# A change to a kernel

A Trainium2 kernel in Tile for eight cores. Each change is traced through the code before it is run; then its result is given, and at the end why.

## The inputs

From the reference program:

~~~python
D_MODEL = 1024
BATCH = 1
SEQ = 2048
DEPTH = 1
MIX_WIDTH = 2 * D_MODEL
CHUNK = 128
GMLP_WIDTH = MIX_WIDTH // 2
GMLP_HEADS = 8
GMLP_HEAD_DIM = GMLP_WIDTH // GMLP_HEADS
SSD_WIDTH = MIX_WIDTH - GMLP_WIDTH
SSD_HEAD_DIM = 64
SSD_HEADS = SSD_WIDTH // SSD_HEAD_DIM
SSD_GROUPS = 4
HEADS_PER_GROUP = SSD_HEADS // SSD_GROUPS
D_STATE = 128
CONV_WIDTH = 4
CONV_DIM = SSD_WIDTH + 2 * SSD_GROUPS * D_STATE
IN_COLS = 3 * GMLP_WIDTH + SSD_WIDTH + CONV_DIM + SSD_HEADS
SPLITS = (GMLP_WIDTH, 2 * GMLP_WIDTH, 3 * GMLP_WIDTH,
          3 * GMLP_WIDTH + SSD_WIDTH, 3 * GMLP_WIDTH + SSD_WIDTH + CONV_DIM)
EPS = 1e-6
DT_MIN = 1e-3
DT_MAX = 1e-1
kernel_name = "hymba_gmlp_ssd_hybrid"
_first_inputs = setup_float32
_narrow_inputs = setup_float32
~~~

The reference program's inputs, by name, type and shape, before any split over the cores:

~~~text
x: bfloat16 [1, 2048, 1024]
pre_norm_w: bfloat16 [1, 1024]
w_in: bfloat16 [1, 1024, 6160]
gmlp_v_norm_w: bfloat16 [1, 1024]
gmlp_v_norm_b: bfloat16 [1, 1024]
gmlp_ws: bfloat16 [1, 8, 128, 128]
gmlp_bs: bfloat16 [1, 8, 128]
gmlp_norm_w: bfloat16 [1, 1024]
conv_w: bfloat16 [1, 4, 2048]
conv_b: bfloat16 [1, 2048]
dt_bias: bfloat16 [1, 16]
a_log: bfloat16 [1, 16]
d_skip: bfloat16 [1, 16]
ssd_norm_w: bfloat16 [1, 1024]
w_out: bfloat16 [1, 2048, 1024]
post_norm_w: bfloat16 [1, 1024]
~~~

## The kernel

This version passes the check below.

~~~python
import numpy as np
from concourse import mybir
import concourse.bass as bass
A = mybir.AluOpType
AF = mybir.ActivationFunctionType
BF = mybir.dt.bfloat16
F32 = mybir.dt.float32
X = mybir.AxisListType.X
P = 128
D = 1024
NCORE = 8
TOK = 256
HALO = 3
GROUP = [list(range(8))]
C_U, C_V, C_ZG, C_Z, C_X, C_DT = 0, 1024, 2048, 3072, 4096, 6144
EPS = 1e-6
def input_shard_spec():
    return {}
def kernel(tc, ins, outs):
    nc = tc.nc
    v, s, g, pe, sp = nc.vector, nc.scalar, nc.gpsimd, nc.tensor, nc.sync
    out = outs[0]
    x = ins["x"][0]
    w_in = ins["w_in"][0].rearrange("(k p) c -> p k c", p=P)
    w_out = ins["w_out"][0].rearrange("(k p) c -> p k c", p=P)
    pid = sp.partition_id()
    from contextlib import ExitStack
    with ExitStack() as es:
        cst = es.enter_context(tc.sbuf_pool(name="cst", bufs=1))
        wp = es.enter_context(tc.sbuf_pool(name="wp", bufs=1))
        wk = es.enter_context(tc.sbuf_pool(name="wk", bufs=2))
        pA = es.enter_context(tc.psum_pool(name="pA", bufs=8))
        every = [nc.dram_tensor(f"every{c}", [8, P, 1024], BF) for c in range(2)]
        def bank(dtype=F32):
            return pA.tile([P, 512 if dtype == F32 else 1024], dtype, name="bank", tag="bank")
        def t2k(name):
            return wk.tile([P, 1024], BF, name=name, tag="t2k", bufs=6)
        s.preload_act_table_set("natural_log_exp_and_others")
        xt = cst.tile([P, 2, D], BF, name="xt")
        xh = t2k("xh")
        hm = cst.tile([P, 1], F32, name="hm")
        mask_np = np.ones((8, HALO, 1), np.float32)
        mask_np[0] = 0.0
        htab = nc.inline_tensor(mask_np)
        for c in range(2):
            sp.dma_start(out=xt[:, c, :], in_=x[bass.ds(pid * TOK + c * P, P), :])
        sp.dma_start(out=xh[:HALO, :], in_=x[bass.ds((pid * TOK + 2048 - HALO) % 2048, HALO), :])
        sp.dma_start(out=hm[:HALO, :], in_=htab[bass.ds(pid, 1), :, :].rearrange("a p o -> (a p) o"))
        rows = cst.tile([P, P], BF, name="rows")
        s.dma_start(out=rows[80:88, :], in_=ins["pre_norm_w"][0].rearrange("(j p) -> j p", p=P))
        s.dma_start(out=rows[0:64, :], in_=ins["conv_w"][0].rearrange("k (j p) -> (k j) p", p=P))
        s.dma_start(out=rows[64:80, :], in_=ins["conv_b"][0].rearrange("(j p) -> j p", p=P))
        def wload(name, c0, pieces, slot=None):
            t = wp.tile([P, 8, 1024], BF, name=name, tag=slot or name)
            q = 1024 // pieces
            for i in range(pieces):
                sp.dma_start(out=t[:, :, i * q:(i + 1) * q], in_=w_in[:, :, c0 + i * q:c0 + (i + 1) * q])
            return t
        def brow(nm):
            t = cst.tile([P, 1024], BF, name="b_" + nm)
            sp.dma_start(out=t[:], in_=ins[nm].broadcast_to([P, 1024]))
            return t
        w_bc = wload("w_bc", C_X + 1024, 4)
        wdt = cst.tile([P, 8, 16], BF, name="wdt")
        sp.dma_start(out=wdt[:], in_=w_in[:, :, C_DT:C_DT + 16])
        sm = cst.tile([P, 3, 16], BF, name="sm")
        for i, nm in enumerate(("dt_bias", "a_log", "d_skip")):
            sp.dma_start(out=sm[:, i, :], in_=ins[nm].broadcast_to([P, 16]))
        w_xs = wload("w_xs", C_X, 2)
        w_v = wload("w_v", C_V, 2)
        wsr = cst.tile([P, 8, P], BF, name="wsr")
        sp.dma_start(out=wsr[:], in_=ins["gmlp_ws"][0].rearrange("h t s -> t h s"))
        w_z = wload("w_z", C_Z, 2, "w_bc")
        bsr = cst.tile([8, P], BF, name="bsr")
        sp.dma_start(out=bsr[:], in_=ins["gmlp_bs"][0])
        vw, vb = brow("gmlp_v_norm_w"), brow("gmlp_v_norm_b")
        w_zg = wload("w_zg", C_ZG, 2)
        w_u = wload("w_u", C_U, 2)
        sw = brow("ssd_norm_w")
        wo = [None, None]
        for hf in (1, 0):
            t = wp.tile([P, 8, 1024], BF, name=f"wo{hf}", tag=("w_v", "w_xs")[hf])
            for i in range(2):
                sp.dma_start(out=t[:, 4 * i:4 * i + 4, :], in_=w_out[:, 8 * hf + 4 * i:8 * hf + 4 * i + 4, :])
            wo[hf] = t
            if hf == 1:
                gw, pw = brow("gmlp_norm_w"), brow("post_norm_w")
        onesb = cst.tile([P, P], BF, name="onesb")
        ident = cst.tile([P, P], BF, name="ident")
        ones = cst.tile([P, P], F32, name="ones")
        U = cst.tile([P, P], F32, name="U")
        Ub = cst.tile([P, P], BF, name="Ub")
        Ls = cst.tile([P, P], F32, name="Ls")
        Lsb = cst.tile([P, P], BF, name="Lsb")
        nhalf = cst.tile([P, 1], F32, name="nhalf")
        epsc = cst.tile([P, 1], F32, name="epsc")
        wsrc = t2k("wsrc")
        v.memset(wsrc[:], 0.0)
        v.memset(epsc[:], EPS)
        v.memset(ones[:], 1.0)
        v.memset(nhalf[:], -0.5)
        g.memset(onesb[:], 1.0)
        g.affine_select(out=ident[:], in_=onesb[:], pattern=[[1, P]], compare_op=A.is_equal, fill=0.0, base=0, channel_multiplier=-1)
        for _ in range(16):
            ps = bank()
            pe.matmul(ps[:], lhsT=wsrc[:, 0:128], rhs=wsrc[:, 0:512], start=True, stop=True)
        g.affine_select(out=U[:], in_=ones[:], pattern=[[1, P]], compare_op=A.is_ge, fill=0.0, base=0, channel_multiplier=-1)
        g.affine_select(out=Ls[:], in_=ones[:], pattern=[[-1, P]], compare_op=A.is_gt, fill=0.0, base=0, channel_multiplier=1)
        g.affine_select(out=Ub[:], in_=onesb[:], pattern=[[1, P]], compare_op=A.is_ge, fill=0.0, base=0, channel_multiplier=-1)
        g.affine_select(out=Lsb[:], in_=onesb[:], pattern=[[-1, P]], compare_op=A.is_gt, fill=0.0, base=0, channel_multiplier=1)
        Ux = cst.tile([P, P, 16], BF, name="Ux")
        g.affine_select(out=Ux[:], in_=onesb[:, 0:16].unsqueeze(1).broadcast_to([P, P, 16]), pattern=[[1, P], [0, 16]], compare_op=A.is_ge, fill=0.0, base=0, channel_multiplier=-1)
        cps = bank(BF)
        pe.transpose(cps[:, 0:88], rows[:88, :], ident[:88, :88])
        cT = cst.tile([P, 88], F32, name="cT")
        v.tensor_copy(cT[:], cps[:, 0:88])
        cTb = cst.tile([P, 88], BF, name="cTb")
        v.tensor_copy(cTb[:], cps[:, 0:88])
        hT = cst.tile([P, 8, HALO + TOK], BF, name="hT")
        ssq = cst.tile([P, 4], F32, name="ssq")
        rst = cst.tile([P, 4], F32, name="rst")
        v.memset(ssq[:], 0.0)
        def rstd(dst, src, n):
            s.activation(dst, src, AF.Ln, bias=epsc[:dst.shape[0], :], scale=1.0 / n)
            s.activation(dst, dst, AF.Exp, scale=-0.5)
        def rms(src, np_, col, c0, n, mask=None):
            if mask is None:
                junk = t2k("junk")
                s.activation(junk[:np_, :], src, AF.Square, accum_out=ssq[:np_, col:col + 1])
            else:
                junk = t2k("junk")
                v.scalar_tensor_tensor(out=junk[:np_, :], in0=src, scalar=1.0, in1=src, op0=A.mult, op1=A.mult, accum_out=ssq[:np_, col:col + 1])
            rstd(rst[:np_, col:col + 1], ssq[:np_, col:col + 1], D)
            if mask is not None:
                v.tensor_tensor(out=rst[:np_, col:col + 1], in0=rst[:np_, col:col + 1], in1=mask, op=A.mult)
            xn = t2k("xn")
            v.tensor_scalar(out=xn[:np_, :], in0=src, scalar1=rst[:np_, col:col + 1], scalar2=None, op0=A.mult)
            ps = bank(BF)
            st = 4 if np_ < P else P
            for k in range(8):
                pe.transpose(ps[:, k * st:k * st + np_], xn[:np_, k * P:(k + 1) * P], ident[:np_, :np_])
            kd = 5 if np_ == P else 8
            v.tensor_tensor(out=hT[:, 0:kd, c0:c0 + n], in0=ps[:, 0:kd * st].rearrange("p (k t) -> p k t", k=kd)[:, :, 0:n],
                            in1=cTb[:, 80:80 + kd].unsqueeze(2).broadcast_to([P, kd, n]), op=A.mult)
            for k in range(kd, 8):
                s.activation(hT[:, k, c0:c0 + n], ps[:, k * st:k * st + n], AF.Copy, scale=cT[:, 80 + k:81 + k])
        rms(xh[:HALO, :], HALO, 2, 0, HALO, mask=hm[:HALO, :])
        rms(xt[:, 0, :], P, 0, HALO, P)
        rms(xt[:, 1, :], P, 1, HALO + P, P)
        def hc(k, c):
            return hT[:, k, HALO + c * P:HALO + (c + 1) * P]
        dps = bank()
        for c in range(2):
            for k in range(8):
                pe.matmul(dps[:, c * 16:(c + 1) * 16], lhsT=hc(k, c), rhs=wdt[:, k, :], start=k == 0, stop=k == 7)
        sm32 = cst.tile([P, 3, 16], F32, name="sm32")
        v.tensor_copy(sm32[:], sm[:])
        aneg = cst.tile([P, 16], F32, name="aneg")
        s.activation(aneg[:], sm32[:, 1, :], AF.Exp)
        dch = cst.tile([P, 8], BF, name="dch")
        v.tensor_copy(dch[0:64, :], sm[0:64, 2, :].rearrange("p (j e) -> p j e", e=2)[:, :, 0])
        v.tensor_copy(dch[64:128, :], sm[64:128, 2, :].rearrange("p (j e) -> p j e", e=2)[:, :, 1])
        dtr = cst.tile([P, 2, 16], F32, name="dtr")
        dta = cst.tile([P, 2, 16], F32, name="dta")
        dt = cst.tile([P, 2, 16], F32, name="dt")
        da = cst.tile([P, 2, 16], F32, name="da")
        dab = cst.tile([P, 2, 16], BF, name="dab")
        v.tensor_tensor(out=dtr[:], in0=dps[:, 0:32].rearrange("p (c h) -> p c h", c=2),
                        in1=sm32[:, 0, :].unsqueeze(1).broadcast_to([P, 2, 16]), op=A.add)
        v.scalar_tensor_tensor(out=dta[:], in0=dtr[:], scalar=-1.0, in1=dtr[:], op0=A.mult, op1=A.max)
        s.activation(dta[:], dta[:], AF.Exp, scale=-1.0)
        s.activation(dta[:], dta[:], AF.Ln, bias=1.0)
        v.scalar_tensor_tensor(out=dt[:], in0=dtr[:], scalar=0.0, in1=dta[:], op0=A.max, op1=A.add)
        v.scalar_tensor_tensor(out=da[:], in0=dt[:], scalar=-1.0, in1=aneg[:].unsqueeze(1).broadcast_to([P, 2, 16]), op0=A.mult, op1=A.mult)
        v.tensor_copy(dab[:], da[:])
        xbc = cst.tile([P, 16, TOK], BF, name="xbc")
        def xproj(wt, m):
            ps = bank()
            for k in range(8):
                pe.matmul(ps[:, 0:HALO + TOK], lhsT=wt[:, k, m * P:(m + 1) * P], rhs=hT[:, k, :], start=k == 0, stop=k == 7)
            return ps
        def silu_b(j, src):
            s.activation(xbc[:, j, :], src, AF.Silu, bias=cT[:, 64 + j:65 + j])
        def dve_raw(j0, wt, m0):
            raw = wk.tile([P, HALO + TOK, 4], BF, name="raw", bufs=3)
            for i in range(4):
                ps = xproj(wt, m0 + i)
                s.activation(raw[:, :, i], ps[:, 0:HALO + TOK], AF.Copy)
            return raw
        def dve_conv(raw, j0):
            acc = wk.tile([P, TOK, 4], BF, name="acc", tag="t2k", bufs=6)
            for k in range(4):
                tap = cTb[:, k * 16 + j0:k * 16 + j0 + 4].unsqueeze(1).broadcast_to([P, TOK, 4])
                if k == 0:
                    v.tensor_tensor(out=acc[:], in0=raw[:, k:k + TOK, :], in1=tap, op=A.mult)
                else:
                    tmp = wk.tile([P, TOK, 4], BF, name="tmp", tag="t2k", bufs=6)
                    v.tensor_tensor(out=tmp[:], in0=raw[:, k:k + TOK, :], in1=tap, op=A.mult)
                    v.tensor_tensor(out=acc[:], in0=acc[:], in1=tmp[:], op=A.add)
            for i in range(4):
                silu_b(j0 + i, acc[:, :, i])
        rawB = dve_raw(8, w_bc, 0)
        lps = bank()
        daf = da[:].rearrange("p c h -> p (c h)")
        pe.matmul(lps[:, 0:32], lhsT=Ls[:], rhs=daf, start=True, stop=True)
        pe.matmul(lps[:, 32:64], lhsT=U[:], rhs=daf, start=True, stop=True)
        pe.matmul(lps[:, 64:96], lhsT=ones[:], rhs=daf, start=True, stop=True)
        ex = cst.tile([P, 3, 2, 16], F32, name="ex")
        s.activation(ex[:].rearrange("p a c h -> p (a c h)"), lps[:, 0:96], AF.Exp)
        fdt = cst.tile([P, 2, 16], BF, name="fdt")
        fde = cst.tile([P, 2, 16], F32, name="fde")
        fdeb = cst.tile([P, 2, 16], BF, name="fdeb")
        fdc = cst.tile([P, 16], BF, name="fdc")
        dcore = cst.tile([P, 16], F32, name="dcore")
        dec = cst.tile([P, 2, 16, P], BF, name="dec")
        def segs(c):
            sr = wk.tile([P, P, 16], BF, name="sr", bufs=1)
            v.tensor_tensor(out=sr[:], in0=Ux[:], in1=dab[:, c].unsqueeze(1).broadcast_to([P, P, 16]), op=A.mult)
            for q in range(4):
                ps = bank()
                pe.matmul(ps[:], lhsT=Lsb[:], rhs=sr[:, 32 * q:32 * q + 32, :].rearrange("p l h -> p (l h)"), start=True, stop=True)
                s.activation(dec[:, c, :, 32 * q:32 * q + 32], ps[:].rearrange("p (l h) -> p h l", h=16), AF.Exp)
        segs(0)
        rawC = dve_raw(12, w_bc, 4)
        dve_conv(rawB, 8)
        segs(1)
        g.tensor_copy(fdt[:], dt[:])
        v.tensor_tensor(out=fde[:], in0=dt[:], in1=ex[:, 0], op=A.mult)
        v.tensor_copy(fdeb[:], fde[:])
        v.tensor_tensor(out=fdc[:], in0=fde[:, 0], in1=ex[:, 2, 1], op=A.mult)
        g.tensor_tensor(out=dcore[:], in0=ex[:, 2, 0], in1=ex[:, 2, 1], op=A.mult)
        dD = cst.tile([P, 8, P], BF, name="dD")
        g.affine_select(out=dD[:], in_=dch[:].unsqueeze(2).broadcast_to([P, 8, P]), pattern=[[0, 8], [1, P]], compare_op=A.is_equal, fill=0.0, base=0, channel_multiplier=-1)
        Ind = cst.tile([8, 8, P], BF, name="Ind")
        g.affine_select(out=Ind[:], in_=onesb[0:8, :].unsqueeze(1).broadcast_to([8, 8, P]), pattern=[[1, 8], [0, P]], compare_op=A.is_equal, fill=0.0, base=0, channel_multiplier=-1)
        rawX0 = dve_raw(0, w_xs, 0)
        dve_conv(rawC, 12)
        rawX1 = dve_raw(4, w_xs, 4)
        dve_conv(rawX0, 0)
        dve_conv(rawX1, 4)
        def tok(j, c):
            return xbc[:, j, c * P:(c + 1) * P]
        def per_head(ap, n=16):
            return ap.rearrange("p (h d) -> p h d", h=n)
        def hb(fac, n=16):
            return fac.unsqueeze(2).broadcast_to([P, n, 64])
        def proj(wt, c):
            res = []
            for n in range(2):
                ps = bank()
                for k in range(8):
                    pe.matmul(ps[:], lhsT=hc(k, c), rhs=wt[:, k, n * 512:(n + 1) * 512], start=k == 0, stop=k == 7)
                res.append(ps)
            return res
        vn = cst.tile([P, 2, 1024], BF, name="vn")
        def v_proj(c):
            ps = proj(w_v, c)
            st = wk.tile([P, 2, 6], F32, name="st")
            for n in range(2):
                v.bn_stats(st[:, n, :], ps[n][:])
            mv = wk.tile([P, 2], F32, name="mv")
            v.bn_aggr(mv[:], st[:].rearrange("p a b -> p (a b)"))
            r = wk.tile([P, 1], F32, name="r")
            v.tensor_scalar(out=r[:], in0=mv[:, 1:2], scalar1=EPS, scalar2=None, op0=A.add)
            g.tensor_tensor(out=r[:], in0=r[:], in1=nhalf[:, 0:1], op=A.pow)
            nm = wk.tile([P, 1], F32, name="nm")
            v.scalar_tensor_tensor(out=nm[:], in0=mv[:, 0:1], scalar=-1.0, in1=r[:], op0=A.mult, op1=A.mult)
            for n in range(2):
                s.activation(vn[:, c, n * 512:(n + 1) * 512], ps[n][:], AF.Identity, bias=nm[:], scale=r[:])
            g.tensor_tensor(out=vn[:, c, :], in0=vn[:, c, :], in1=vw[:], op=A.mult)
            v.tensor_tensor(out=vn[:, c, :], in0=vn[:, c, :], in1=vb[:], op=A.add)
        Bt = cst.tile([P, 2, 512], BF, name="Bt")
        xdt = cst.tile([P, 2, 1024], BF, name="xdt")
        xde = cst.tile([P, 2, 1024], BF, name="xde")
        xdc = wp.tile([P, 1024], BF, name="xdc", tag="xdc")
        M = dec
        def b_tok(c):
            ps = bank(BF)
            for q in range(4):
                pe.transpose(ps[:, q * P:(q + 1) * P], tok(8 + q, c), ident[:])
            s.activation(Bt[:, c, :], ps[:, 0:512], AF.Copy)
        def cb_m(c):
            ps = bank()
            for q in range(4):
                pe.matmul(ps[:, q * P:(q + 1) * P], lhsT=tok(8 + q, c), rhs=tok(12 + q, c), start=True, stop=True)
            cb = wk.tile([P, 4, P], BF, name="cb")
            v.tensor_tensor(out=cb[:], in0=ps[:].rearrange("p (q l) -> p q l", q=4), in1=Ub[:].unsqueeze(1).broadcast_to([P, 4, P]), op=A.mult)
            for q in range(4):
                v.tensor_tensor(out=M[:, c, 4 * q:4 * q + 4, :], in0=dec[:, c, 4 * q:4 * q + 4, :],
                                in1=cb[:, q].unsqueeze(1).broadcast_to([P, 4, P]), op=A.mult)
        def x_tok(c):
            ps = bank(BF)
            for j in range(8):
                pe.transpose(ps[:, j * P:(j + 1) * P], tok(j, c), ident[:])
            xk = t2k("xk")
            if c == 0:
                v.tensor_tensor(out=per_head(xdc[:]), in0=per_head(ps[:]), in1=hb(fdc[:]), op=A.mult)
            else:
                v.tensor_tensor(out=per_head(xde[:, c, :]), in0=per_head(ps[:]), in1=hb(fdeb[:, c]), op=A.mult)
            s.activation(xk[:], ps[:], AF.Copy)
            return xk
        v_proj(0)
        b_tok(0)
        b_tok(1)
        v_proj(1)
        cb_m(0)
        cb_m(1)
        xk1 = x_tok(1)
        xk0 = x_tok(0)
        send = cst.tile([P, 8, 132], BF, name="send")
        got = cst.tile([P, 8, 132], BF, name="got")
        back = cst.tile([P, 8, P], BF, name="back")
        sinit = cst.tile([P, 8, P], BF, name="sinit")
        sinit1 = cst.tile([P, 8, P], BF, name="sinit1")
        cc = es.enter_context(tc.collective(replica_groups=GROUP, shared_outs=[got[:], sinit[:]] + [e[:] for e in every], sems=4))
        for n in range(2):
            ps = bank()
            for q in (2 * n, 2 * n + 1):
                cols = slice(q * 256, (q + 1) * 256)
                lc = slice((q % 2) * 256, (q % 2 + 1) * 256)
                pe.matmul(ps[:, lc], lhsT=Bt[:, 0, q * P:(q + 1) * P], rhs=xdc[:, cols], start=True, stop=False)
                pe.matmul(ps[:, lc], lhsT=Bt[:, 1, q * P:(q + 1) * P], rhs=xde[:, 1, cols], start=False, stop=True)
            s.activation(send[:, 4 * n:4 * n + 4, 0:128], ps[:].rearrange("p (r f) -> p r f", r=4), AF.Copy)
        v.tensor_copy(send[:, :, 128:132].bitcast(F32), dcore[:].rearrange("p (r e) -> p r e", e=2))
        inc = cc.remote_dma_broadcast_einops(got[:], send[:], remote_sem=cc.sems[0], rearrange="R p S f -> S p R f")
        cc.wait_inc(cc.sems[0], inc, acquire=[got[:]])
        g.tensor_tensor(out=per_head(xdt[:, 0, :]), in0=per_head(xk0[:]), in1=hb(fdt[:, 0]), op=A.mult)
        g.tensor_tensor(out=per_head(xdt[:, 1, :]), in0=per_head(xk1[:]), in1=hb(fdt[:, 1]), op=A.mult)
        g.tensor_tensor(out=per_head(xde[:, 0, :]), in0=per_head(xk0[:]), in1=hb(fdeb[:, 0]), op=A.mult)
        sz = cst.tile([P, 2, 1024], BF, name="sz")
        sg = cst.tile([P, 2, 1024], BF, name="sg")
        def gate(dst, wt, c):
            for n, ps in enumerate(proj(wt, c)):
                s.activation(dst[:, c, n * 512:(n + 1) * 512], ps[:], AF.Silu)
        gate(sz, w_z, 0)
        pre = wk.tile([P, 8, P], F32, name="pre", tag="sr", bufs=1)
        dj = got[:, :, 128:132].bitcast(F32)
        v.memset(pre[:, 0, :], 0.0)
        for j in range(7):
            for e in range(2):
                hh = slice(e * 64, (e + 1) * 64)
                v.scalar_tensor_tensor(out=pre[:, j + 1, hh], in0=pre[:, j, hh], scalar=dj[:, j, e:e + 1], in1=got[:, j, hh], op0=A.mult, op1=A.add)
        v.tensor_copy(back[:], pre[:])
        inc = cc.remote_dma_broadcast_einops(sinit[:], back[:], remote_sem=cc.sems[1], rearrange="R p S f -> S p R f")
        cc.wait_inc(cc.sems[1], inc, acquire=[sinit[:]])
        ypre = cst.tile([P, 2, 1024], BF, name="ypre")
        def ydiag(c):
            for n in range(2):
                ps = bank()
                for j in range(4 * n, 4 * n + 4):
                    jl = j - 4 * n
                    pe.matmul(ps[:, jl * P:(jl + 1) * P], lhsT=tok(j, c), rhs=dD[:, j, :], start=jl == 0, stop=False, skip_group_check=True)
                    for h in (2 * j, 2 * j + 1):
                        hl = h - 8 * n
                        pe.matmul(ps[:, hl * 64:(hl + 1) * 64], lhsT=M[:, c, h, :], rhs=xdt[:, c, h * 64:(h + 1) * 64], start=False, stop=hl == 7, skip_group_check=True)
                s.activation(ypre[:, c, n * 512:(n + 1) * 512], ps[:], AF.Copy)
        ydiag(0)
        gate(sz, w_z, 1)
        ydiag(1)
        S0 = wp.tile([P, 1024], BF, name="S0", tag="xdc")
        for n in range(2):
            ps = bank()
            for q in (2 * n, 2 * n + 1):
                lc = slice((q % 2) * 256, (q % 2 + 1) * 256)
                pe.matmul(ps[:, lc], lhsT=Bt[:, 0, q * P:(q + 1) * P], rhs=xde[:, 0, q * 256:(q + 1) * 256], start=True, stop=True)
            s.activation(S0[:, n * 512:(n + 1) * 512], ps[:], AF.Copy)
        wsT = cst.tile([P, 8, P], BF, name="wsT")
        ps = bank(BF)
        for h in range(8):
            pe.transpose(ps[:, h * P:(h + 1) * P], wsr[:, h, :], ident[:])
        v.tensor_tensor(out=wsT[:], in0=ps[:].rearrange("p (h t) -> p h t", h=8), in1=Ub[:].unsqueeze(1).broadcast_to([P, 8, P]), op=A.mult)
        sinf = [sinit[:].rearrange("p r f -> p (r f)"), sinit1[:].rearrange("p r f -> p (r f)")]
        yT = wp.tile([P, 2, 16, P], BF, name="yT", tag="yT")
        def to_yT(ysrc, c, j0):
            ps = bank(BF)
            for j in range(8):
                pe.transpose(ps[:, j * P:(j + 1) * P], ysrc[:, j * P:(j + 1) * P], ident[:])
            s.activation(yT[:, c, j0:j0 + 8, :].rearrange("p j t -> p (j t)"), ps[:], AF.Copy)
        def norm_scale(y, ng, wrow):
            w = 1024 // ng
            junk = t2k("junk")
            ss = wk.tile([P, 8], F32, name="ss")
            for h in range(ng):
                hh = slice(h * w, (h + 1) * w)
                s.activation(junk[:, hh], y[:, hh], AF.Square, accum_out=ss[:, h:h + 1])
            rstd(ss[:, 0:ng], ss[:, 0:ng], w)
            yw = t2k("yw")
            v.tensor_tensor(out=yw[:], in0=y[:], in1=wrow[:], op=A.mult)
            for h in range(ng):
                hh = slice(h * w, (h + 1) * w)
                v.tensor_scalar(out=yw[:, hh], in0=yw[:, hh], scalar1=ss[:, h:h + 1], scalar2=None, op0=A.mult)
            return yw
        def ssd(c):
            y = t2k("y")
            for n in range(2):
                ps = bank()
                for q in (2 * n, 2 * n + 1):
                    lc = slice((q % 2) * 256, (q % 2 + 1) * 256)
                    pe.matmul(ps[:, lc], lhsT=tok(12 + q, c), rhs=sinf[c][:, q * 256:(q + 1) * 256], start=True, stop=True)
                cols = slice(n * 512, (n + 1) * 512)
                v.tensor_tensor(out=per_head(y[:, cols], 8), in0=per_head(ps[:], 8), in1=hb(ex[:, 1, c, 8 * n:8 * n + 8], 8), op=A.mult)
            v.tensor_tensor(out=y[:], in0=y[:], in1=ypre[:, c, :], op=A.add)
            v.tensor_tensor(out=y[:], in0=y[:], in1=sz[:, c, :], op=A.mult)
            return y
        ug = sg
        def u_proj(c):
            for n, ps in enumerate(proj(w_u, c)):
                cols = slice(n * 512, (n + 1) * 512)
                v.tensor_tensor(out=ug[:, c, cols], in0=ps[:], in1=sg[:, c, cols], op=A.mult)
        def gmlp(c):
            y = t2k("y")
            for n in range(2):
                ps = bank()
                pe.matmul(ps[:], lhsT=bsr[:], rhs=Ind[:, 4 * n:4 * n + 4, :].rearrange("p h d -> p (h d)"), start=True, stop=False, skip_group_check=True)
                for h in range(4 * n, 4 * n + 4):
                    hl = h - 4 * n
                    pe.matmul(ps[:, hl * P:(hl + 1) * P], lhsT=wsT[:, h, :], rhs=vn[:, c, h * P:(h + 1) * P], start=False, stop=hl == 3, skip_group_check=True)
                cols = slice(n * 512, (n + 1) * 512)
                v.tensor_tensor(out=y[:, cols], in0=ps[:], in1=ug[:, c, cols], op=A.mult)
            return y
        v.tensor_tensor(out=per_head(sinf[1]), in0=per_head(sinf[0]), in1=hb(ex[:, 2, 0]), op=A.mult)
        v.tensor_tensor(out=sinf[1], in0=sinf[1], in1=S0[:], op=A.add)
        def outproj(c, hf, acc):
            for n in range(2):
                for k in range(8):
                    pe.matmul(acc[n][:], lhsT=yT[:, c, 8 * hf + k, :], rhs=wo[hf][:, k, n * 512:(n + 1) * 512], start=hf == 1 and k == 0, stop=hf == 0 and k == 7)
        def finish(c, acc):
            junk = t2k("junk")
            so = wk.tile([P, 2], F32, name="so")
            o = t2k("o")
            s.activation(junk[:, 0:512], acc[0][:], AF.Square, accum_out=so[:, 0:1])
            v.tensor_scalar(out=so[:, 0:1], in0=so[:, 0:1], scalar1=1.0 / D, scalar2=EPS, op0=A.mult, op1=A.add)
            v.tensor_tensor(out=junk[:, 0:512], in0=acc[0][:], in1=pw[:, 0:512], op=A.mult)
            s.activation(o[:, 512:1024], acc[1][:], AF.Square, accum_out=so[:, 1:2])
            v.tensor_tensor(out=junk[:, 512:1024], in0=acc[1][:], in1=pw[:, 512:1024], op=A.mult)
            s.activation(so[:, 1:2], so[:, 1:2], AF.Ln, bias=so[:, 0:1], scale=1.0 / D)
            s.activation(so[:, 1:2], so[:, 1:2], AF.Exp, scale=-0.5)
            v.scalar_tensor_tensor(out=o[:], in0=junk[:], scalar=so[:, 1:2], in1=xt[:, c, :], op0=A.mult, op1=A.add)
            inc = cc.remote_dma_broadcast_einops(every[c][:], o[:], remote_sem=cc.sems[2 + c], repeat="R p f -> S R p f")
            cc.wait_inc(cc.sems[2 + c], inc, acquire=[every[c][:]])
            sp.dma_start(out=out[0].rearrange("(r c p) f -> c r p f", c=2, p=P)[c], in_=every[c][:])
        ET = mybir.EngineType
        with tc.manual_schedule(engines={ET.PE, ET.Activation, ET.DVE}):
            gate(sg, w_zg, 0)
            gate(sg, w_zg, 1)
            s.preload_act_table_set("natural_log_exp_and_others")
            y0 = ssd(0)
            y1 = ssd(1)
            s0 = norm_scale(y0, 4, sw)
            u_proj(0)
            to_yT(s0, 0, 8)
            g0 = gmlp(0)
            s1 = norm_scale(y1, 4, sw)
            n0 = norm_scale(g0, 8, gw)
            u_proj(1)
            acc0 = [bank(), bank()]
            outproj(0, 1, acc0)
            to_yT(s1, 1, 8)
            g1 = gmlp(1)
            to_yT(n0, 0, 0)
            n1 = norm_scale(g1, 8, gw)
            outproj(0, 0, acc0)
            finish(0, acc0)
            acc1 = [bank(), bank()]
            outproj(1, 1, acc1)
            to_yT(n1, 1, 0)
            outproj(1, 0, acc1)
            finish(1, acc1)
~~~

## The check

Each version is built for the chip and then run in the instruction-level simulator with its race detector on. The run must end, and the outputs must be finite and agree with the reference within bounds. A version can fail by a data race, a semaphore race, a deadlock, NaN or inf, wrong values, a read of memory that it has not written, or a refusal by the build. The simulator fills memory that was never written with NaN and refuses most reads of bytes that still belong to an earlier tile. Tile gives a tile its slot at its first write; tiles of one tag take their slots in the order in which the code first writes them, while other ready work may be reordered; a deadlock over slots is found when the kernel is built.

## Change 1, to the kernel above

~~~diff
--- before.py
+++ after.py
@@ -1,6 +1,8 @@
 import numpy as np
 from concourse import mybir
 import concourse.bass as bass
+from concourse.libnrt import PhysicalAddress, logical_to_physical_core_id
+from concourse.kernels.custom_comms.operand import get_peer_info
 A = mybir.AluOpType
 AF = mybir.ActivationFunctionType
 BF = mybir.dt.bfloat16
@@ -16,6 +18,10 @@
 EPS = 1e-6
 def input_shard_spec():
     return {}
+def core_address(arm, logical):
+    return PhysicalAddress.from_phys(logical_to_physical_core_id(logical, arm.node_id_4), node_id=arm.node_id_4)
+def peer(arm, src, dst):
+    return get_peer_info(core_address(arm, src), core_address(arm, dst))
 def kernel(tc, ins, outs):
     nc = tc.nc
     v, s, g, pe, sp = nc.vector, nc.scalar, nc.gpsimd, nc.tensor, nc.sync
@@ -30,7 +36,6 @@
         wp = es.enter_context(tc.sbuf_pool(name="wp", bufs=1))
         wk = es.enter_context(tc.sbuf_pool(name="wk", bufs=2))
         pA = es.enter_context(tc.psum_pool(name="pA", bufs=8))
-        every = [nc.dram_tensor(f"every{c}", [8, P, 1024], BF) for c in range(2)]
         def bank(dtype=F32):
             return pA.tile([P, 512 if dtype == F32 else 1024], dtype, name="bank", tag="bank")
         def t2k(name):
@@ -312,7 +317,8 @@
         back = cst.tile([P, 8, P], BF, name="back")
         sinit = cst.tile([P, 8, P], BF, name="sinit")
         sinit1 = cst.tile([P, 8, P], BF, name="sinit1")
-        cc = es.enter_context(tc.collective(replica_groups=GROUP, shared_outs=[got[:], sinit[:]] + [e[:] for e in every], sems=4))
+        es1 = ExitStack()
+        cc = es1.enter_context(tc.collective(replica_groups=GROUP, shared_outs=[got[:], sinit[:]], sems=2))
         for n in range(2):
             ps = bank()
             for q in (2 * n, 2 * n + 1):
@@ -343,6 +349,7 @@
         v.tensor_copy(back[:], pre[:])
         inc = cc.remote_dma_broadcast_einops(sinit[:], back[:], remote_sem=cc.sems[1], rearrange="R p S f -> S p R f")
         cc.wait_inc(cc.sems[1], inc, acquire=[sinit[:]])
+        es1.close()
         ypre = cst.tile([P, 2, 1024], BF, name="ypre")
         def ydiag(c):
             for n in range(2):
@@ -424,6 +431,20 @@
             for n in range(2):
                 for k in range(8):
                     pe.matmul(acc[n][:], lhsT=yT[:, c, 8 * hf + k, :], rhs=wo[hf][:, k, n * 512:(n + 1) * 512], start=hf == 1 and k == 0, stop=hf == 0 and k == 7)
+        def gather(c, o, orow):
+            for arm in tc.SwitchCoreId([mybir.EngineType.Pool, mybir.EngineType.SP]):
+                r = arm.logical % 8
+                if r == 0:
+                    if c == 0:
+                        fc.wait_entry_barrier(synchronizes=[e[:] for e in every])
+                    total = 0
+                    for k in range(1, 8):
+                        total += peer(arm, arm.logical + k, arm.logical).peer_dma_mask.bit_count()
+                    fc.wait_inc(fc.sems[c], total, acquire=[every[c][:]])
+                    sp.dma_start(out=orow[:, 1:8, :], in_=every[c][:])
+                else:
+                    to = peer(arm, arm.logical, arm.logical - r)
+                    fc.remote_dma(every[c][:, r - 1, :], o[:], remote_sem=fc.sems[c], pid=to.peer_pid, routing_id=to.peer_routing_id, dma_engine_mask=to.peer_dma_mask)
         def finish(c, acc):
             junk = t2k("junk")
             so = wk.tile([P, 2], F32, name="so")
@@ -436,9 +457,9 @@
             s.activation(so[:, 1:2], so[:, 1:2], AF.Ln, bias=so[:, 0:1], scale=1.0 / D)
             s.activation(so[:, 1:2], so[:, 1:2], AF.Exp, scale=-0.5)
             v.scalar_tensor_tensor(out=o[:], in0=junk[:], scalar=so[:, 1:2], in1=xt[:, c, :], op0=A.mult, op1=A.add)
-            inc = cc.remote_dma_broadcast_einops(every[c][:], o[:], remote_sem=cc.sems[2 + c], repeat="R p f -> S R p f")
-            cc.wait_inc(cc.sems[2 + c], inc, acquire=[every[c][:]])
-            sp.dma_start(out=out[0].rearrange("(r c p) f -> c r p f", c=2, p=P)[c], in_=every[c][:])
+            orow = out[0].rearrange("(r c p) f -> c p r f", c=2, p=P)[c]
+            sp.dma_start(out=orow[:, 0, :], in_=o[:])
+            gather(c, o, orow)
         ET = mybir.EngineType
         with tc.manual_schedule(engines={ET.PE, ET.Activation, ET.DVE}):
             gate(sg, w_zg, 0)
@@ -453,6 +474,8 @@
             s1 = norm_scale(y1, 4, sw)
             n0 = norm_scale(g0, 8, gw)
             u_proj(1)
+            every = [wp.tile([P, 7, 1024], BF, name=f"every{c}", tag=("w_zg", "w_u")[c]) for c in range(2)]
+            fc = es.enter_context(tc.collective(replica_groups=GROUP, shared_outs=[e[:] for e in every], sems=2))
             acc0 = [bank(), bank()]
             outproj(0, 1, acc0)
             to_yT(s1, 1, 8)
~~~

### Trace

1. The diff, hunk by hunk.
- Imports: adds `PhysicalAddress`, `logical_to_physical_core_id`, `get_peer_info`.
- Helpers `core_address` and `peer(arm, src, dst)`: routing for one pair of cores.
- The two DRAM tensors `every`, [8, P, 1024] BF, are removed.
- `cc` now shares only `got` and `sinit`, has `sems=2`, and lives on its own stack `es1`.
- `es1.close()` follows the second `cc.wait_inc`.
- `gather(c, o, orow)`: a switch on core id over Pool and SP; core 0 waits and stores, the others send.
- `finish`: the broadcast, its wait and its full store go; a store of `o` into `orow[:, 0, :]` plus `gather` come in.
- Inside the manual schedule: SBUF tiles `every[c]` [P, 7, 1024] under tags `w_zg` and `w_u`, and a second collective `fc` with two semaphores.

2. Names. `gather` uses `every` and `fc`, which are assigned later in `kernel`. Both are closure variables, assigned after `u_proj(1)`; the first call is `finish(0, acc0)`, further down. `cc.sems[2 + c]` was used only in `finish`, and those lines are gone, so `sems=2` covers the remaining `cc.sems[0]` and `cc.sems[1]`. No stale name remains.

3. Space. `every[c]` takes 7 * 1024 * 2 = 14,336 bytes per partition. The tag's earlier tile is [P, 8, 1024] BF, 16,384 bytes. A tag's slot has the maximum size, so SBUF does not grow.

4. Slot ownership on one core. `w_zg` is read by `gate(sg, w_zg, 0)` and `gate(sg, w_zg, 1)`, both ahead of the new tile. `w_u` is read by `u_proj(0)` and `u_proj(1)`; the tile calls follow `u_proj(1)`. With `bufs=1` the new tiles must wait for those matmuls, and all readers stand earlier in the PE order. Could slot waiting form a cycle? No later matmul reads `w_zg` or `w_u`; `outproj` reads `wo`, which lies under `w_v` and `w_xs`. Nothing the old tiles need waits on the new ones.

5. Remote side of the same slot. Core 5 may reach `finish(0)` while core 0 still runs `u_proj(1)` on `w_u`. What stops core 5's write? The tiles are declared in `shared_outs` of `fc`, a fresh collective, so its entry barrier covers them. Core 0 sends nothing, and calls `fc.wait_entry_barrier(synchronizes=[e[:] for e in every])` itself. The senders have only `fc.remote_dma(...)`, with no printed barrier call. The passing broadcasts also carry none, although `got` and `sinit` are written remotely. That `remote_dma` itself takes the entry wait is not printed; the explicit call in the only arm without a send fits that reading. The Trainium skill does not say. This remains a risk, not a finding.

6. Semaphore values. For c = 0 on core 0, `total` sums the mask bit counts for k = 1, 2, ..., 7, each `peer(arm, k, 0)`. Core 1 sends with `peer(arm, 1, 0)`, core 4 with `peer(arm, 4, 0)`, core 7 with `peer(arm, 7, 0)`. Source and destination agree on both sides, so the mask whose bits are counted is the mask given as `dma_engine_mask`. Can one sender's early increments stand in for another's data? The wait asks for the sum over all seven, so it opens only when every engine of every sender has posted; the Trainium skill's DMA page says each participating engine's increment lands after that engine's data. c = 1 uses `fc.sems[1]` with its own count. Two chunks in flight therefore never share a semaphore.

7. Shapes and row placement. Original rows are (r c p), and core pid loads tokens from `pid * TOK + c * P`. `orow` is [p, r, f] for one c. Core 1 writes `every[c][:, 0, :]`, core 4 index 3, core 7 index 6; all are [P, 1024] against `o` [P, 1024], BF on both ends. Core 0 stores [P, 7, 1024] into `orow[:, 1:8, :]`, and `o` into `orow[:, 0, :]`. The eight blocks are disjoint and complete on core 0, and no byte of `every` is read before a sender wrote it. The SP store is plain BF to BF, legal on that queue.

8. Order of reads. The SP store of `every[c]` comes after `fc.wait_inc(..., acquire=[every[c][:]])` in the same arm, which registers the remote writes. `o` is a t2k tile read by the SP store and by the Pool send. Its slot can go on only after both; Tile tracks those reads. `finish(1)` allocates its own `o`, one of six slots.

9. Hang? Core 0's Pool and SP block in the c = 0 arm until seven sends arrive. What would they hold up? After `finish(0)`, no `g.` instruction remains, and SP's next work is the stores of c = 1. Senders wait for no data from core 0 after its ready signal, which needs only `u_proj(1)`. PE, ScalarE and VectorE are outside the switch. No cycle appears.

10. Removed waits. The old `cc.wait_inc` for `every` goes together with its DRAM store. Closing `cc` early comes after both of its waits; `sinit` is read later by `ssd` and by the `sinit1` products, under the acquire. What the close emits to separate its semaphores from those of `fc` is not printed.

11. Outputs elsewhere. On core 4, `out` receives only `orow[:, 0, :]`, its own rows in block 0's place, and blocks 1 to 7 stay unwritten. If every core's `out` were compared, this would be wrong or NaN at once. The check line does not say which core is compared. The inputs are whole on each core, and the gather builds one complete result on core 0, so a comparison on core 0 succeeds.

12. Weighing. No printed line produces a certain failure on core 0. Two risks rest on unseen parts: the comparison of other cores' `out`, and the senders' implicit entry wait. The riskiest new access is the remote write into the former `w_zg` and `w_u` slots, closed by `shared_outs=[e[:] for e in every]` with the barrier of `fc`. The forecast is a pass, with moderate confidence.

Verdict before the run: it passes the check (chance of passing: 66 in 100).

### Result

The version passed the check.

## Why change 1 passed

A near version read memory that it had not written, or went out of bounds:

~~~text
concourse.bass_interp.WorkerFailure: Worker process crashed during simulation: 3 (exit code 1), 8 (exit code 1)
Worker 3 raised RuntimeError: Attempt to read data for sbuf tensor every0_1070 (id: 130) accessed memory that's potentially conflicting with
- w_zg_149 (line 59, id: 20)
(The other workers' errors are in this exception's `raised`, and on stderr.)
~~~

From that version to this one:

~~~diff
--- before.py
+++ after.py
@@ -432,6 +432,6 @@
                 for k in range(8):
                     pe.matmul(acc[n][:], lhsT=yT[:, c, 8 * hf + k, :], rhs=wo[hf][:, k, n * 512:(n + 1) * 512], start=hf == 1 and k == 0, stop=hf == 0 and k == 7)
-        def gather(c, o):
-            for arm in tc.SwitchCoreId([mybir.EngineType.Pool]):
+        def gather(c, o, orow):
+            for arm in tc.SwitchCoreId([mybir.EngineType.Pool, mybir.EngineType.SP]):
                 r = arm.logical % 8
                 if r == 0:
@@ -442,4 +442,5 @@
                         total += peer(arm, arm.logical + k, arm.logical).peer_dma_mask.bit_count()
                     fc.wait_inc(fc.sems[c], total, acquire=[every[c][:]])
+                    sp.dma_start(out=orow[:, 1:8, :], in_=every[c][:])
                 else:
                     to = peer(arm, arm.logical, arm.logical - r)
@@ -459,6 +460,5 @@
             orow = out[0].rearrange("(r c p) f -> c p r f", c=2, p=P)[c]
             sp.dma_start(out=orow[:, 0, :], in_=o[:])
-            gather(c, o)
-            sp.dma_start(out=orow[:, 1:8, :], in_=every[c][:])
+            gather(c, o, orow)
         ET = mybir.EngineType
         with tc.manual_schedule(engines={ET.PE, ET.Activation, ET.DVE}):
~~~

The place most likely to break is the read of `every[c]`. Only core 0 receives; the seven others push their rows to it, so their own `every[c]` is never written.

In the near version `sp.dma_start(out=orow[:, 1:8, :], in_=every[c][:])` stood after `gather(c, o)`, outside the switch, so every core ran it. On a sender, `every0` had no writer and its bytes still belonged to the earlier tile of its tag. The message says this: worker 3 read `every0_1070`, which conflicts with `w_zg_149`.

Here the store stands in the `r == 0` arm, after `fc.wait_inc(fc.sems[c], total, acquire=[every[c][:]])`. `wait_inc` holds no engine; it makes this core's later accesses of `every[c]` wait for the count. Inside the arm, the store waits for core 0's `total`, the sum of `bit_count()` over the masks that the seven senders pass as `dma_engine_mask`. SP had to join the switch's engine list, since the store is issued there.

The deciding rule comes from the message and the simulator's stated check: most reads of bytes that still belong to an earlier tile are refused, as the near version's read of `every0` was. Reuse of core 0's slots is covered by the entry barrier of `fc`, since `every` is declared in its `shared_outs`; how the senders take that barrier is not printed.

On a chip. No chip run of this version is shown, and a pass in the simulator leaves that open.

The trace in hindsight. The forecast was right. Steps 7 and 8 decide it: seven blocks are written on core 0, and the store sits in that arm behind the acquire.

Step 9 is false in "Core 0's Pool and SP block in the c = 0 arm until seven sends arrive": `fc.wait_inc` is called without `block_collective=True`, so it executes nothing and holds no engine; later accesses of `every[c]` wait, here SP's store. Its conclusion of no cycle stands.

The numbers recount: 14,336 against 16,384 bytes, seven senders, eight blocks.

Steps 5 and 10 rested on lines left out. The pass settles, for the simulator, the senders' entry order, the early `es1.close()`, and step 11's doubt over the other cores' `out`.

To carry over. When a broadcast to all cores becomes a gather to one, check that every local read of the receive tile stands in the receiving core's arm, behind its acquire, because on senders that tile has no writer.
